# Regrouping the cross-attention K/V projections into 512-column halves, with new weight packing and PSUM bank assignment

A Trainium2 kernel in Tile, reviewed for correctness before it was run.

## The reference

~~~python
import math
import jax, jax.numpy as jnp
from jax import lax
import numpy as np
D_MODEL = 1024
BATCH = 1
SEQ = 512
DEPTH = 1
CHUNK = 64
QBLK = 128
MEM_LEN = 256
EPS = 1e-6
POOL_WIDTH = D_MODEL // 4
POOL_GROUPS = 4
POOL_GDIM = POOL_WIDTH // POOL_GROUPS
POOL_WINDOWS = (2, 4, 8, 16)
RWKV_WIDTH = D_MODEL // 4
RWKV_HEAD = 64
RWKV_HEADS = RWKV_WIDTH // RWKV_HEAD
D_DECAY_LORA = 64
D_AAA_LORA = 64
D_GATE_LORA = 128
RWKV_COLS = 3 * RWKV_WIDTH + D_DECAY_LORA + D_AAA_LORA + D_GATE_LORA
RWKV_SPLITS = tuple(int(i) for i in np.cumsum(
    [RWKV_WIDTH, RWKV_WIDTH, RWKV_WIDTH, D_DECAY_LORA, D_AAA_LORA]))
RWKV_GN_EPS = 64e-5
DIFF_WIDTH = D_MODEL // 2
DIFF_HEADS = 4
DIFF_VDIM = DIFF_WIDTH // DIFF_HEADS
DIFF_QK = DIFF_VDIM // 2
DIFF_COLS = 3 * DIFF_WIDTH
P_IN = POOL_WIDTH + RWKV_COLS + DIFF_COLS
XA_HEADS = 4
XA_HEAD = D_MODEL // XA_HEADS
D_FF = 2816
CONV_W = 3
kernel_name = "hybrid_pool_rwkv7_diffattn_streaming_encoder"
F32 = jnp.float32
def rms_normalize(x, eps=EPS):
    xf = x.astype(F32)
    return xf * lax.rsqrt(jnp.mean(xf * xf, axis=-1, keepdims=True) + eps)
def rmsnorm(x, g):
    return (rms_normalize(x) * g.astype(F32)).astype(x.dtype)
def shift_right(x, n=1):
    return jnp.pad(x, ((0, 0), (n, 0), (0, 0)))[:, :x.shape[1]]
def alibi_slopes(n_heads):
    return jnp.asarray(2.0 ** (-8.0 * (np.arange(n_heads) + 1) / n_heads), dtype=F32)
def pool_mixer(u, w_grp, scale):
    B, S, _ = u.shape
    ug = u.astype(F32).reshape(B, S, POOL_GROUPS, POOL_GDIM)
    t = jnp.arange(S)
    outs = []
    for gi, w in enumerate(POOL_WINDOWS):
        c = jnp.cumsum(ug[:, :, gi], axis=1)
        win_sum = c - shift_right(c, w)
        count = jnp.minimum(t + 1, w).astype(F32)[None, :, None]
        outs.append(win_sum / count - ug[:, :, gi])
    d = jnp.stack(outs, axis=2)
    y = jnp.einsum('bsgc,gcd->bsgd', d, w_grp.astype(F32))
    return (y.reshape(B, S, POOL_WIDTH) * scale.astype(F32)).astype(u.dtype)
def wkv7_scan(r, decay, k, v, a_vec, b_vec):
    B, S, H, N = r.shape
    def step(s, inp):
        r_t, w_t, k_t, v_t, a_t, b_t = inp
        sa = jnp.einsum('bhvk,bhk->bhv', s, a_t)
        s = (s * w_t[:, :, None, :] + sa[..., None] * b_t[:, :, None, :]
             + v_t[..., None] * k_t[:, :, None, :])
        y = jnp.einsum('bhvk,bhk->bhv', s, r_t)
        return s, y
    seq_first = lambda a: jnp.moveaxis(a, 1, 0)
    s0 = jnp.zeros((B, H, N, N), F32)
    _, ys = lax.scan(step, s0, (seq_first(r), seq_first(decay), seq_first(k),
                                seq_first(v), seq_first(a_vec), seq_first(b_vec)))
    return jnp.moveaxis(ys, 0, 1)
def rwkv7_mixer(z, mu, w0, w2, a0, a2, g2, k_k, k_a, r_k, ln_w, ln_b):
    B, S, _ = z.shape
    H, N = RWKV_HEADS, RWKV_HEAD
    zf = z.astype(F32)
    zm = zf + mu.astype(F32) * (shift_right(zf) - zf)
    r, k, v, wd, ad, gd = jnp.split(zm, RWKV_SPLITS, axis=-1)
    w = -jax.nn.softplus(-(w0 + jnp.tanh(wd) @ w2)) - 0.5
    a = jax.nn.sigmoid(a0 + ad @ a2)
    g = jax.nn.sigmoid(gd) @ g2
    heads = lambda t: t.reshape(B, S, H, N)
    r, w, k, v, a = heads(r), heads(w), heads(k), heads(v), heads(a)
    kk = k * k_k.astype(F32).reshape(H, N)
    kk = kk / jnp.maximum(jnp.sqrt(jnp.sum(kk * kk, -1, keepdims=True)), 1e-12)
    k = k * (1.0 + (a - 1.0) * k_a.astype(F32).reshape(H, N))
    decay = jnp.exp(-jnp.exp(w))
    y = wkv7_scan(r, decay, k, v, -kk, kk * a)
    mean = jnp.mean(y, -1, keepdims=True)
    var = jnp.mean(jnp.square(y - mean), -1, keepdims=True)
    y = ((y - mean) * lax.rsqrt(var + RWKV_GN_EPS)).reshape(B, S, RWKV_WIDTH)
    y = y * ln_w.astype(F32) + ln_b.astype(F32)
    bonus = jnp.sum(r * k * r_k.astype(F32), -1, keepdims=True) * v
    y = y + bonus.reshape(B, S, RWKV_WIDTH)
    return (y * g).astype(z.dtype)
def diff_attention(z, q_norm, k_norm, lq1, lk1, lq2, lk2, subln, lambda_init):
    B, S, _ = z.shape
    H = DIFF_HEADS
    q, k, v = jnp.split(z.astype(F32), 3, axis=-1)
    q = rms_normalize(q.reshape(B, S, H, 2, DIFF_QK)) * q_norm.astype(F32)
    k = rms_normalize(k.reshape(B, S, H, 2, DIFF_QK)) * k_norm.astype(F32)
    v = v.reshape(B, S, H, DIFF_VDIM)
    lam = (jnp.exp(jnp.sum(lq1.astype(F32) * lk1.astype(F32)))
           - jnp.exp(jnp.sum(lq2.astype(F32) * lk2.astype(F32))) + lambda_init)
    slopes = alibi_slopes(H)
    nblk = S // QBLK
    qb = q.reshape(B, nblk, QBLK, H, 2, DIFF_QK).transpose(1, 0, 2, 3, 4, 5)
    kpos = jnp.arange(S)
    kchunk = kpos // CHUNK
    scale = DIFF_QK ** -0.5
    def block(args):
        q_blk, start = args
        qpos = start + jnp.arange(QBLK)
        s = jnp.einsum('bqhcd,bkhcd->bhcqk', q_blk, k) * scale
        dist = jnp.abs(qpos[:, None] - kpos[None, :]).astype(F32)
        bias = -slopes[:, None, None, None] * dist
        visible = kchunk[None, :] <= (qpos // CHUNK)[:, None]
        s = jnp.where(visible, s + bias, -jnp.inf)
        p = jax.nn.softmax(s, axis=-1)
        p = p[:, :, 0] - lam * p[:, :, 1]
        return jnp.einsum('bhqk,bkhd->bqhd', p, v)
    starts = jnp.arange(nblk) * QBLK
    o = lax.map(block, (qb, starts))
    o = jnp.moveaxis(o, 0, 1).reshape(B, S, H, DIFF_VDIM)
    o = rms_normalize(o) * subln.astype(F32) * (1.0 - lambda_init)
    return o.reshape(B, S, DIFF_WIDTH).astype(z.dtype)
def memory_cross_attention(xn, memn, wq, wk, wv, wo, q_norm, k_norm):
    B, S, _ = xn.shape
    M = memn.shape[1]
    q = rms_normalize((xn @ wq).reshape(B, S, XA_HEADS, XA_HEAD)) * q_norm.astype(F32)
    k = rms_normalize((memn @ wk).reshape(B, M, XA_HEADS, XA_HEAD)) * k_norm.astype(F32)
    v = (memn @ wv).reshape(B, M, XA_HEADS, XA_HEAD).astype(F32)
    s = jnp.einsum('bshd,bmhd->bhsm', q, k) * (XA_HEAD ** -0.5)
    p = jax.nn.softmax(s, axis=-1)
    o = jnp.einsum('bhsm,bmhd->bshd', p, v).reshape(B, S, D_MODEL).astype(xn.dtype)
    return o @ wo
def conv_ffn(xn, w_up, conv_w, conv_b, w_down):
    h = xn @ w_up
    a, b = jnp.split(h, 2, axis=-1)
    rhs = conv_w.reshape(CONV_W, 1, D_FF).astype(a.dtype)
    c = lax.conv_general_dilated(a, rhs, window_strides=(1,), padding=[(CONV_W - 1, 0)],
                                 dimension_numbers=('NWC', 'WIO', 'NWC'),
                                 feature_group_count=D_FF) + conv_b
    return (jax.nn.gelu(c, approximate=False) * b) @ w_down
def setup_inputs(seed: int = 0) -> dict:
    key = jax.random.key(seed)
    ks = iter(jax.random.split(key, 40))
    nrm = lambda shape, s: jax.random.normal(next(ks), shape, F32) * s
    gain = lambda shape: 1.0 + 0.02 * jax.random.normal(next(ks), shape, F32)
    L = DEPTH
    return {
        "x": nrm((BATCH, SEQ, D_MODEL), 1.0),
        "mem": nrm((BATCH, MEM_LEN, D_MODEL), 1.0),
        "mix_norm_g": gain((L, D_MODEL)),
        "w_in": nrm((L, D_MODEL, P_IN), D_MODEL ** -0.5),
        "pool_w": nrm((L, POOL_GROUPS, POOL_GDIM, POOL_GDIM), POOL_GDIM ** -0.5),
        "pool_scale": gain((L, POOL_WIDTH)),
        "rwkv_mu": jax.random.uniform(next(ks), (L, RWKV_COLS), F32),
        "rwkv_w0": jax.random.uniform(next(ks), (L, RWKV_WIDTH), F32, -5.0, -1.0),
        "rwkv_w2": nrm((L, D_DECAY_LORA, RWKV_WIDTH), 0.5 * D_DECAY_LORA ** -0.5),
        "rwkv_a0": nrm((L, RWKV_WIDTH), 0.1),
        "rwkv_a2": nrm((L, D_AAA_LORA, RWKV_WIDTH), 0.5 * D_AAA_LORA ** -0.5),
        "rwkv_g2": nrm((L, D_GATE_LORA, RWKV_WIDTH), D_GATE_LORA ** -0.5),
        "rwkv_k_k": 0.85 + nrm((L, RWKV_WIDTH), 0.05),
        "rwkv_k_a": 1.0 + nrm((L, RWKV_WIDTH), 0.05),
        "rwkv_r_k": nrm((L, RWKV_HEADS, RWKV_HEAD), 0.1),
        "rwkv_ln_w": gain((L, RWKV_WIDTH)),
        "rwkv_ln_b": nrm((L, RWKV_WIDTH), 0.02),
        "diff_q_norm": gain((L, 2, DIFF_QK)),
        "diff_k_norm": gain((L, 2, DIFF_QK)),
        "diff_lq1": nrm((L, DIFF_QK), 0.1),
        "diff_lk1": nrm((L, DIFF_QK), 0.1),
        "diff_lq2": nrm((L, DIFF_QK), 0.1),
        "diff_lk2": nrm((L, DIFF_QK), 0.1),
        "diff_subln": gain((L, DIFF_VDIM)),
        "w_out": nrm((L, D_MODEL, D_MODEL), D_MODEL ** -0.5),
        "xa_norm_g": gain((L, D_MODEL)),
        "mem_norm_g": gain((L, D_MODEL)),
        "xa_wq": nrm((L, D_MODEL, D_MODEL), D_MODEL ** -0.5),
        "xa_wk": nrm((L, D_MODEL, D_MODEL), D_MODEL ** -0.5),
        "xa_wv": nrm((L, D_MODEL, D_MODEL), D_MODEL ** -0.5),
        "xa_wo": nrm((L, D_MODEL, D_MODEL), D_MODEL ** -0.5),
        "xa_q_norm": gain((L, XA_HEAD)),
        "xa_k_norm": gain((L, XA_HEAD)),
        "ffn_norm_g": gain((L, D_MODEL)),
        "ffn_w_up": nrm((L, D_MODEL, 2 * D_FF), D_MODEL ** -0.5),
        "ffn_conv_w": nrm((L, CONV_W, D_FF), CONV_W ** -0.5),
        "ffn_conv_b": nrm((L, D_FF), 0.02),
        "ffn_w_down": nrm((L, D_FF, D_MODEL), D_FF ** -0.5),
    }
def reference(x, mem, mix_norm_g, w_in, pool_w, pool_scale,
              rwkv_mu, rwkv_w0, rwkv_w2, rwkv_a0, rwkv_a2, rwkv_g2,
              rwkv_k_k, rwkv_k_a, rwkv_r_k, rwkv_ln_w, rwkv_ln_b,
              diff_q_norm, diff_k_norm, diff_lq1, diff_lk1, diff_lq2, diff_lk2, diff_subln,
              w_out, xa_norm_g, mem_norm_g, xa_wq, xa_wk, xa_wv, xa_wo, xa_q_norm, xa_k_norm,
              ffn_norm_g, ffn_w_up, ffn_conv_w, ffn_conv_b, ffn_w_down):
    h = x
    for l in range(DEPTH):
        lambda_init = 0.8 - 0.6 * math.exp(-0.3 * l)
        z = rmsnorm(h, mix_norm_g[l]) @ w_in[l]
        z_pool = z[..., :POOL_WIDTH]
        z_rwkv = z[..., POOL_WIDTH:POOL_WIDTH + RWKV_COLS]
        z_diff = z[..., POOL_WIDTH + RWKV_COLS:]
        y_pool = pool_mixer(z_pool, pool_w[l], pool_scale[l])
        y_rwkv = rwkv7_mixer(z_rwkv, rwkv_mu[l], rwkv_w0[l], rwkv_w2[l], rwkv_a0[l],
                             rwkv_a2[l], rwkv_g2[l], rwkv_k_k[l], rwkv_k_a[l],
                             rwkv_r_k[l], rwkv_ln_w[l], rwkv_ln_b[l])
        y_diff = diff_attention(z_diff, diff_q_norm[l], diff_k_norm[l], diff_lq1[l],
                                diff_lk1[l], diff_lq2[l], diff_lk2[l], diff_subln[l],
                                lambda_init)
        y = jnp.concatenate([y_pool, y_rwkv, y_diff], axis=-1)
        h = h + y @ w_out[l]
        h = h + memory_cross_attention(rmsnorm(h, xa_norm_g[l]), rmsnorm(mem, mem_norm_g[l]),
                                       xa_wq[l], xa_wk[l], xa_wv[l], xa_wo[l],
                                       xa_q_norm[l], xa_k_norm[l])
        h = h + conv_ffn(rmsnorm(h, ffn_norm_g[l]), ffn_w_up[l], ffn_conv_w[l],
                         ffn_conv_b[l], ffn_w_down[l])
    return h
_drawn_inputs = setup_inputs
def setup_inputs(seed=0):
    import zlib
    import numpy as np
    out = dict(_drawn_inputs(seed))
    spreads = {}
    factors = {'pool_scale': 6.931,
     'rwkv_w2': 8.0,
     'rwkv_a0': 5.871,
     'rwkv_k_k': 6.923,
     'rwkv_k_a': 4.497,
     'rwkv_ln_w': 8.0,
     'rwkv_ln_b': 8.0,
     'diff_q_norm': 5.9,
     'diff_k_norm': 6.265,
     'diff_lq1': 4.719,
     'diff_lk1': 6.959,
     'diff_lq2': 3.716,
     'diff_lk2': 6.397,
     'diff_subln': 5.241,
     'xa_norm_g': 8.0,
     'mem_norm_g': 8.0,
     'xa_q_norm': 8.0,
     'xa_k_norm': 8.0,
     'ffn_norm_g': 4.317,
     'ffn_conv_b': 6.006}
    for name, (base, spread) in spreads.items():
        noise = np.random.default_rng([zlib.crc32(name.encode()), seed]).standard_normal(out[name].shape)
        drawn = base * np.exp(spread * noise) if base else spread * noise
        out[name] = __import__('jax').numpy.asarray(drawn.astype(out[name].dtype))
    for name, factor in factors.items():
        out[name] = (out[name] * factor).astype(out[name].dtype)
    return out
~~~

## The kernel before

This version passed the check below.

Parts that the change does not touch are left out, as marked.

~~~python
import math
from contextlib import ExitStack
import numpy as np
import concourse.bass as bass
import concourse.tile as tile
from concourse import mybir
from concourse._compat import with_exitstack
F32 = mybir.dt.float32
F32R = mybir.dt.float32r
AF = mybir.ActivationFunctionType
ALU = mybir.AluOpType
AX = mybir.AxisListType
P = 128
S = 512
D = 1024
NK = D // P
M = 256
H = 4
C = 64
NC = S // C
FF = 2816
NF = FF // P
EPS = 1e-6
GN_EPS = 64e-5
CDEC = math.exp(-0.5)
LAMBDA_INIT = 0.8 - 0.6 * math.exp(0.0)
NEG = -1e30
_PCOLS = [("mix_norm_g", 8), ("xa_norm_g", 8), ("mem_norm_g", 8), ("ffn_norm_g", 8),
# ... lines 29 to 36 left out
NPC = _o
MC = {"pool_w": 0, "wa2": 256, "g2": 512, "lqk": 768}
NMC = 768 + 256
CC = {"ident": 0, "mask": 128, "bones": 256, "ones": 384, "cnt": 512, "invw": 544}
NCC = 546
def _consts():
    p = np.arange(P)
    c = np.zeros((P, NCC), np.float32)
    c[:, 0:128] = np.eye(P)
    j, t = (p % 64)[:, None], np.arange(64)[None, :]
    c[:, 128:192] = j <= t
    c[:, 192:256] = j < t
    same = (p[:, None] // 64) == (p[None, :] // 64)
    c[:, 256:384] = same
    c[:, 384:512] = 1.0
    w = np.array([[2, 8], [4, 16]], np.float32)[p // 64]
    c[:, 512:544] = (1.0 / np.minimum(np.arange(16)[None, None, :] + 1, w[:, :, None])).reshape(P, 32)
    c[:, 544:546] = 1.0 / w
    kl = np.broadcast_to(np.arange(S)[None, :] - 384, (P, S))
    b = -np.abs(p[:, None] - kl).astype(np.float32)
    b[(kl >= 64) & (p[:, None] < 64)] = NEG
    return c, np.ascontiguousarray(b)
def _pack(inputs):
    I = {k: np.asarray(v) for k, v in inputs.items()}
    f = {k: v[0] for k, v in I.items()}
    cols = []
    for n, w in _PCOLS:
        cols.append(f[n].reshape(w, P).T)
    pvec = np.concatenate(cols, 1)
    z64 = np.zeros((64, 64), np.float32)
    pw = f["pool_w"]
    pool = [np.block([[pw[2 * i], z64], [z64, pw[2 * i + 1]]]) for i in range(2)]
    wa2 = np.concatenate([f["rwkv_w2"], f["rwkv_a2"]], 0)
    lqk = np.concatenate([f["diff_lq1"], f["diff_lk1"], f["diff_lq2"], f["diff_lk2"]])
    pmat = np.concatenate(pool + [wa2, f["rwkv_g2"], np.tile(lqk[None], (P, 1))], 1)
    def fgroup(w, c0, ko):
        g = w[:, c0:c0 + 256].reshape(-1, P, 256)[list(ko)].transpose(1, 0, 2)
        return [g[:, 0:4].reshape(P, 1024), g[:, 4:8].reshape(P, 1024)]
    def tgroup(w):
        g = w.reshape(-1, P, 512).transpose(1, 0, 2)
        return [g[:, 2 * i:2 * i + 2].reshape(P, 1024) for i in range(g.shape[1] // 2)]
    def fpair(w, c0, c1, ko):
        a, b = fgroup(w, c0, ko), fgroup(w, c1, ko)
        return [a[0], b[0], a[1], b[1]]
    std = tuple(range(8))
    u = []
    wi = f["w_in"]
    for c0 in (1024, 256, 512, 768):
        u += fgroup(wi, c0, std)
    qk = [np.concatenate([wi[:, 1280 + c:1536 + c], wi[:, 1792 + c:2048 + c]], 1) for c in (0, 256)]
    one = lambda us: [[x] for x in us]
    kv = [fgroup(f[w], c0, std) for w in ("xa_wk", "xa_wv") for c0 in range(0, 1024, 256)]
    mix = {"A": one(tgroup(qk[0])), "V": one(tgroup(wi[:, 2304:2816])), "B": one(tgroup(qk[1])),
           "z": one(fgroup(wi, 0, std)),
           "K": kv,
           "w": one(fpair(f["w_out"], 0, 256, std) + fpair(f["w_out"], 512, 768, std))}
    for name in MIX:
        if name in mix:
            u += mix[name].pop(0)
    for w, ko in ((f["xa_wq"], std), (f["xa_wo"], std)):
        u += fpair(w, 0, 256, ko) + fpair(w, 512, 768, ko)
    for g in range(11):
        u += fpair(f["ffn_w_up"], g * 256, FF + g * 256, std)
    wd = f["ffn_w_down"].reshape(NF // 2, 2, P, 2, 512)
    wdown = np.stack([wd[:, 0, :, 0], wd[:, 0, :, 1], wd[:, 1, :, 1], wd[:, 1, :, 0]], 1)
    wpack = np.stack(u, 0)
    cst, bias = _consts()
    return {
        "xt": np.ascontiguousarray(I["x"][0].T),
        "memt": np.ascontiguousarray(I["mem"][0].T),
        "wp": np.ascontiguousarray(wpack),
        "wd": np.ascontiguousarray(wdown),
        "pvec": np.ascontiguousarray(pvec),
        "pmat": np.ascontiguousarray(pmat),
        "cst": cst,
        "bias": bias,
    }
WCFG = (3, 4, 5, 5, 2)
TB = {"xh": 8, "xl": 9, "d": 16, "r": 18, "t": 5, "b": 5, "p": 4, "kv": 8}
WARM = 8
XS, LAG = 4, 3
MIX = ("iiiAAiiAAiiViVVVtjztqsyuzsjsyjsoajcBBoamconBpucjpmmBucmuccqKssccsgKsqkkososoKseogKkfsq1Ken"
       "ossoKfsKxensofooxfxxfk2fnefxwxfxwKwwwxwww1H2QQQQRSQST1RT2STSQQQRSOTOSTORO21TOSOTSTXOOXXXXX"
       "XXN")
class _Weights:
    def __init__(self, tc, pool, wp, ahead, nraw, nhi, nlo, parts=1):
        self.tc, self.nc, self.pool, self.wp = tc, tc.nc, pool, wp
        self.ahead, self.nraw, self.nhi, self.nlo, self.parts = ahead, nraw, nhi, nlo, parts
# ... lines 125 to 127 left out
    def load(self):
        nc, m = self.nc, 1024 // self.parts
        i, j = divmod(self.next, self.parts)
        with self.tc.high_priority():
            raw = self.pool.tile([P, m], F32, name=f"wr{i}_{j}", tag="wraw", bufs=self.nraw)
            hi = self.pool.tile([P, m], F32R, name=f"wh{i}_{j}", tag="whi", bufs=self.nhi)
            lo = self.pool.tile([P, m], F32R, name=f"wl{i}_{j}", tag="wlo", bufs=self.nlo)
            dma = nc.sync.dma_start(raw, self.wp[i, :, j * m:(j + 1) * m]).ins
            nc.scalar.activation(hi, raw, AF.Copy)
            nc.vector.tensor_tensor(lo, raw, hi.bitcast(F32), ALU.subtract)
        self.got.setdefault(i, []).append((hi, lo))
        self.next += 1
        return dma
    def ensure(self, upto):
        while self.next < (min(upto, self.n - 1) + 1) * self.parts:
            self.load()
    def get(self, width):
        i = self.used
        self.used += 1
# ... lines 147 to 150 left out
def trunk_body(ctx: ExitStack, tc: tile.TileContext, A):
    nc = tc.nc
    xt, memt, out = A["xt"], A["memt"], A["out"]
    cp = ctx.enter_context(tc.tile_pool(name="cp", bufs=1))
    keep = ctx.enter_context(tc.tile_pool(name="keep", bufs=1))
    sbx = ExitStack()
    sb = sbx.enter_context(tc.tile_pool(name="sb", bufs=1))
    pp = ctx.enter_context(tc.tile_pool(name="pp", bufs=1, space=bass.MemoryType.PSUM))
    cnt = [0]
    def slot(tag, bufs, shape=(P, 512), dt=F32, nm=None):
        cnt[0] += 1
        pool = keep if tag in ("d", "t", "r", "rb") else sb
        return pool.tile(list(shape), dt, name=f"{nm or tag}_{cnt[0]}", tag=tag, bufs=bufs)
    def xh(dt=F32R, shape=(P, 512)):
        return slot("xh", TB["xh"], shape, dt)
    def xl(dt=F32R, shape=(P, 512)):
        return slot("xl", TB["xl"], shape, dt)
    def dsl(dt=F32, shape=(P, 512)):
        return slot("d", TB["d"], shape, dt)
# ... lines 170 to 175 left out
    def pslot(dt=F32R, shape=(P, 512)):
        return slot("p", TB["p"], shape, dt)
    def kvs(dt=F32, shape=(P, 512)):
        return slot("kv", TB["kv"], shape, dt)
    def small(role, shape, bufs=4):
        return slot("s_" + role, bufs, shape)
    def ps(tag, nm=None):
        cnt[0] += 1
        if tag in ("a0", "a1"):
            return pp.tile([P, 512], F32, name=f"{nm or 'ps'}_{cnt[0]}", tag=tag, bufs=1)
        return pp.tile([P, 512], F32, name=f"{nm or 'ps'}_{cnt[0]}", tag=tag, bufs=2)
    def pr(nm=None):
        return ps("pr", nm)
    def pd(nm=None):
        return ps("pd", nm)
    pre_el = []
    V, G, ACT, PE = nc.vector, nc.gpsimd, nc.scalar, nc.tensor
    mm = PE.matmul
    wz = sb.tile([P, 512], mybir.dt.bfloat16, name="wz")
    G.memset(wz, 0.0)
    pt = ps("pr", "warm")
    for _ in range(WARM):
        mm(pt, wz[:, 0:P], wz, start=True, stop=True)
    W = _Weights(tc, keep, A["wp"], *WCFG)
    pv = cp.tile([P, NPC], F32, name="pv")
    cs = cp.tile([P, NCC], F32, name="cs")
    pm = sb.tile([P, NMC], F32, name="pm")
# ... lines 203 to 205 left out
    def after(ins, earlier):
        tc.add_manual_dep(ins, earlier.name, mybir.DependencyInfo(
# ... lines 208 to 229 left out
    def cc(n, w=P):
        return cs[:, CC[n]:CC[n] + w]
    ident, ones = cc("ident"), cc("ones")
    mhalf = cp.tile([P, 8], F32, name="mhalf")
    G.memset(mhalf, -0.5)
    epst = cp.tile([P, 2], F32, name="epst")
    G.memset(epst[:, 0:1], EPS)
    G.memset(epst[:, 1:2], GN_EPS)
    def split(src, dhi, dlo, scale=None):
        if scale is None:
            ins = ACT.activation(dhi, src, AF.Copy)
            V.tensor_tensor(dlo, src, dhi.bitcast(F32), ALU.subtract)
        else:
            ins = ACT.activation(dhi, src, AF.Copy, scale=scale)
            V.scalar_tensor_tensor(dlo, src, scale, dhi.bitcast(F32), ALU.mult, ALU.subtract)
        return ins.ins
    sig_ins, el_ins = [], []
    def act_sg(*a, **k):
        sig_ins.append(ACT.activation(*a, **k).ins)
    def act_el(*a, **k):
        with tc.issue_after(pre_el[0]):
            el_ins.append(ACT.activation(*a, **k).ins)
    def mm3(out, lh, ll, rh, rl, start, stop):
        mm(out, lh, rh, start=start, stop=False)
        mm(out, lh, rl, start=False, stop=False)
        mm(out, ll, rh, start=False, stop=stop)
    def funit(pts, acts, ks, first, last):
        w = W.get(256)
        n = len(ks)
        order = ([(c, j) for c in range(2) for j in range(n)] if last
                 else [(c, j) for j in range(n) for c in range(2)])
        for c, j in order:
            ah, al = acts[ks[j]]
            sl = slice(c * P, (c + 1) * P)
            mm3(pts[c][:, 0:ah.shape[1]], w[j][0][:, sl], w[j][1][:, sl], ah, al,
                first and j == 0, last and j == n - 1)
    def fgroup(acts, evac, tags):
        pts = [ps(t) for t in tags]
        ks = range(8)
        funit(pts, acts, ks[0:4], True, False)
        funit(pts, acts, ks[4:8], False, True)
        for c in range(2):
            evac(c, pts[c])
    def tgroup(acts, nt, evac):
        pts = []
        def step(u):
# ... lines 276 to 289 left out
    def sumsq(tiles, n, alloc, eng=V, behind=()):
# ... lines 291 to 300 left out
        return tot
    def colsum(tot, n, tag="pr"):
        pt = ps(tag, "colsum")
        for i in range(n // P):
# ... lines 305 to 307 left out
    def rstd_cols(tot, n, nm, tag="pr"):
        nt = n // P
        ms = cp.tile([P, nt], F32, name=f"{nm}_ms")
        V.tensor_scalar(ms, colsum(tot, n, tag), 1.0 / D, EPS, ALU.mult, ALU.add)
        r = cp.tile([P, nt], F32, name=f"{nm}_rstd")
# ... lines 313 to 334 left out
    rs2 = cp.tile([P, 4], F32, name="rs2")
    V.scalar_tensor_tensor(rs2, rstd_x, 1.0 / 64, rstd_x, ALU.mult, ALU.mult)
    mu1 = cp.tile([P, 8], F32, name="mu1")
# ... lines 338 to 346 left out
    RA = [bs(F32, (P, NC, 128)) for _ in range(2)]
    VT = [rs() for _ in range(2)]
    KB = [bs(F32, (P, NC, 128)) for _ in range(2)]
# ... lines 350 to 367 left out
    pend = cp.tile([P, 2, NC], F32, name="pend")
# ... lines 369 to 416 left out
    AV = [rs(F32, (P, 2, H, 64)) for _ in range(4)]
# ... lines 418 to 451 left out
    TR, TA = [], ([], [])
    BK = []
    for q in range(4):
        pts = [pr("T"), pr("T")]
        for c in range(2):
            for p in range(2):
# ... lines 458 to 476 left out
    RT = [rs() for _ in range(2)]
    for p in range(2):
        ACT.activation(r3(RT[p]), RA[p][:, :, 0:64], AF.Copy)
    def trv(c, p):
        return TR[c // 2][:, 2 * (c % 2) + p]
# ... lines 482 to 484 left out
    for q in range(4):
        pt = pr("W0")
        p4 = pt.rearrange("p (c h v) -> p c h v", c=2, h=4)
        for c in range(2):
            for h in range(H):
                mm(p4[0:64, c, h, :], tav(2 * q + c, h)[64:128], AV[q][64:128, c, h, :],
                   start=True, stop=True)
        w0 = kvs(F32, (64, 2, H, 64))
        ACT.activation(w0, p4[0:64], AF.Copy)
        W0.append(w0)
    mraw = []
    for k in range(4):
        t = kvs(F32, (P, 2, M))
        nc.scalar.dma_start(t, memt[2 * k * P:(2 * k + 2) * P, :].rearrange("(a p) m -> p a m", p=P))
        mraw.append(t)
    inv = {}
    def inv_start():
        NT = bs(F32, (64, 32, 32))
        for q2 in range(2):
            for hh in range(2):
                for q in range(2):
# ... lines 506 to 508 left out
                    if q == 0:
                        G.tensor_copy(dst, src)
                    else:
                        ACT.activation(dst, src, AF.Copy)
        Mi = inv["M"] = bs(F32, (64, 32, 32))
        V.transpose(Mi.rearrange("p t j -> p (t j)"), NT.rearrange("p t s -> p (t s)"))
        inv["tmp"] = bs(F32, (64, 32, 32))
    def inv_rows(lo, hi):
        Mi, tmp = inv["M"], inv["tmp"]
        for j in range(lo, hi):
            n = 31 - j
            a0 = Mi[:, j + 1:32, j:j + 1].to_broadcast([64, n, j])
            a1 = Mi[:, j:j + 1, 0:j].to_broadcast([64, n, j])
            o = tmp[:, 0:n, 0:j]
            V.tensor_tensor(o, a0, a1, ALU.mult)
            V.tensor_tensor(Mi[:, j + 1:32, 0:j], Mi[:, j + 1:32, 0:j], o, ALU.add)
    Y, X1 = [], []
    def inv_end():
# ... lines 527 to 529 left out
        V.transpose(Yt.rearrange("p t s -> p (t s)"), Mi.rearrange("p t j -> p (t j)"))
        Y.extend(bs(F32, (64, 16, 64)) for _ in range(2))
        X1.append(bs(F32, (32, 32, 32)))
        V.transpose(X1[0].rearrange("p s c -> p c s"), Mi[0:32].rearrange("p t j -> p j t"))
        for i in range(2):
            G.memset(Y[i][32:64, :, 0:32], 0.0)
            for q in range(2):
                o = 32 * q
                ACT.activation(Y[i][o:o + 32, :, o:o + 32],
                               Yt[o:o + 32, :, 16 * i:16 * i + 16].rearrange("p t s -> p s t"), AF.Copy)
    qkn = {}
    def ev_qk(which):
        def f(t, pt):
            o = dsl()
            with tc.high_priority():
                ACT.activation(o, pt, AF.Copy)
            o3 = o.rearrange("p (g e) -> p g e", e=64)
            sq = ts()
            ACT.activation(sq, o, AF.Square)
            ms = small("ms", (P, 8))
            V.tensor_reduce(ms, sq.rearrange("p (g e) -> p g e", e=64), AX.X, ALU.add)
# ... lines 551 to 564 left out
    lam = cp.tile([P, 1], F32, name="lam")
    l2 = cp.tile([P, 2], F32, name="lam2")
# ... lines 567 to 573 left out
    gq = cp.tile([P, 8], F32, name="gq")
    for h in range(H):
        G.tensor_scalar(gq[:, 4 + h:5 + h], pcol("diff_q_norm"), 0.125 * 4.0 ** (h + 1), None, ALU.mult)
    G.tensor_scalar(gq[:, 1:2], pcol("diff_subln"), 1.0 - LAMBDA_INIT, None, ALU.mult)
    ydf, qks = [], {}
    qz = [[sb.tile([P, 512], F32R, name=f"qz{c}{i}", tag=f"qz{c}{i}", bufs=1) for i in range(2)]
# ... lines 580 to 583 left out
    def qk_t(h):
        hp, hl = h // 2, h % 2
        qk = None
        for w, gcol in ((0, gq[:, 4 + h:5 + h]), (1, pcol("diff_k_norm"))):
            pt = pd("qkT")
            for t in range(4):
                c0 = 256 * w + hl * P
                PE.transpose(pt[:, t * P:(t + 1) * P], qkn[hp, t][:, c0:c0 + P], ident)
            if w:
                hi, lo = dsl(F32R), dsl(F32R)
                split(pt, hi, lo, gcol)
                qk = (hi, lo)
            else:
                for c in range(2):
                    rows = slice(64 * c, 64 * c + 64)
                    split(pt[rows], qz[c][0][rows], qz[c][1][rows], gcol[rows])
        return qk
    po, sc0 = {}, {}
    def diff_s(h, i):
        qk = qks[h]
        n = P * (i + 1)
        nmx, Z, rz = small("nmx", (P, 2)), small("Z", (P, 2)), small("rz", (P, 2))
        sc = []
        for c in range(2):
            st = pr("S") if h == 0 else ps("b", "S")
            qs = slice(i * P, (i + 1) * P)
            mm3(st[:, 0:n], qz[c][0][:, qs], qz[c][1][:, qs], qk[0][:, 0:n], qk[1][:, 0:n], True, True)
            s = ts()
            V.tensor_tensor_reduce(s[:, 0:n], st[:, 0:n], bias[:, 384 - P * i:S],
                                   -(0.25 ** (h + 1)), 3e38, ALU.add, ALU.min, nmx[:, c:c + 1])
            sc.append(s)
        for c in range(2):
            act_el(sc[c][:, 0:n], sc[c][:, 0:n], AF.Exp, scale=-1.0, bias=nmx[:, c:c + 1],
                   accum_out=Z[:, c:c + 1])
        V.reciprocal(rz, Z)
        V.tensor_scalar(rz[:, 1:2], rz[:, 1:2], lam, None, ALU.mult)
        if i >= 2:
            ACT.activation(sc[1][:, 0:n], sc[1][:, 0:n], AF.Copy, scale=rz[:, 1:2])
        else:
            V.tensor_scalar(sc[1][:, 0:n], sc[1][:, 0:n], rz[:, 1:2], None, ALU.mult)
        V.scalar_tensor_tensor(sc[0][:, 0:n], sc[0][:, 0:n], rz[:, 0:1], sc[1][:, 0:n],
                               ALU.mult, ALU.subtract)
        sc0[h, i] = sc[0]
    def diff_o(h, pair, keys):
        if h not in po:
            po[h] = pd("o") if h == 0 else ps("a1", "o") if h == 1 else pr("o")
        pt, m, cols = pd("pT"), 0, []
        for b in keys:
            qs = [i for i in pair if i >= b]
            cols.append((b, m, qs[0] * P, len(qs) * P))
            for i in qs:
                PE.transpose(pt[:, m:m + P], sc0[h, i][:, b * P:(b + 1) * P], ident)
                m += P
        ph, pl = pslot(), pslot()
        split(pt[:, 0:m], ph[:, 0:m], pl[:, 0:m])
        hs = slice(h * P, (h + 1) * P)
        for b, c, q0, n in cols:
            mm3(po[h][:, q0:q0 + n], vd[b][0][:, hs], vd[b][1][:, hs], ph[:, c:c + n], pl[:, c:c + n],
                b == 0, b == pair[1])
    def diff_norm(h):
        y, iv = (slot("y", 1) if h == 0 else dsl()), ts()
        ACT.activation(iv, po[h], AF.Square)
        pt = pd("ss") if h < 2 else pr("ss")
        mm(pt, ones, iv, start=True, stop=True)
        iv = ts()
        act_el(iv, pt, AF.Ln, scale=1.0 / P, bias=epst[:, 0:1])
        act_el(iv, iv, AF.Exp, scale=-0.5)
        V.scalar_tensor_tensor(y, po[h], gq[:, 1:2], iv, ALU.mult, ALU.mult)
        ydf.append(y)
    TX, U0, ATs = [], [], []
    def tx(i):
        if i == 0:
            TX.append(bs(F32, (64, 32, 32)))
        pt = pr("TX")
        p3 = pt.rearrange("p (s t) -> p s t", t=32)
        for s in range(16):
            g = 16 * i + s
            mm(p3[32:64, s, :], tav(g // 4, g % 4)[0:32, 32:64], X1[0][0:32, g, :],
               start=True, stop=True)
        ACT.activation(TX[0][32:64, 16 * i:16 * i + 16, :], p3[32:64], AF.Copy)
    def y12(i):
        pt = pr("Y12")
        p3 = pt.rearrange("p (s t) -> p s t", t=32)
        for s in range(16):
            g = 16 * i + s
            mm(p3[0:32, s, :], TX[0][32:64, g, :], Y[i][32:64, s, 32:64], start=True, stop=True)
        ACT.activation(Y[i][0:32, :, 32:64], p3[0:32], AF.Copy)
    def u0(q):
        pt = pr("U0")
        p4 = pt.rearrange("p (c h v) -> p c h v", c=2, h=4)
        for c in range(2):
            for h in range(H):
                s = (2 * q + c) * 4 + h
                mm(p4[0:64, c, h, :], Y[s // 16][:, s % 16, :], W0[q][:, c, h, :],
                   start=True, stop=True)
        if q % 2 == 0:
            U0.append(bs(F32, (64, 4, H, 64)))
        ACT.activation(U0[-1][:, (2 * q) % 4:(2 * q) % 4 + 2], p4[0:64], AF.Copy)
    def at(q):
        if q == 0:
            ATs.append(sb.tile([P, 2 * NC * 64 + 64], F32, name="at", tag="at", bufs=1))
            G.memset(ATs[0][:, 2 * NC * 64:], 0.0)
        pt = pr("AT")
        p4 = pt.rearrange("p (c h t) -> p c h t", c=4, h=2)
        for c in range(4):
            for h in range(H):
                cg = 4 * q + c
                s = cg * 4 + h
                o = (h % 2) * 64
                mm(p4[o:o + 64, c, h // 2, :], AV[cg // 2][0:64, cg % 2, h, :],
                   Y[s // 16][:, s % 16, :], start=True, stop=True)
        ACT.activation(ATs[0][:, 512 * q:512 * q + 512], pt, AF.Copy)
    zp, zpt = [], []
    def z_pool(i):
        if i == 0:
            zpt.extend(ps("b") for _ in range(2))
            funit(zpt, xn, range(0, 4), True, False)
            return
        funit(zpt, xn, range(4, 8), False, True)
        for pt in zpt:
            u = slot("zp", 2)
            V.tensor_tensor(u, pt, rbx, ALU.mult)
            zp.append(u)
    mn, mtot = [], []
    rsm = cp.tile([P, 2], F32, name="rsm")
    rm = {}
    def mem_split(k):
        t = mraw[k]
        hi, lo = xh(F32R, (P, 2, M)), xh(F32R, (P, 2, M))
        for a in range(2):
            split(t[:, a], hi[:, a], lo[:, a], pcol("mem_norm_g", 2 * k + a))
            mn.append((hi[:, a], lo[:, a]))
    def mem_stats(k):
        if k == 4:
            rm[0] = rstd_cols(mtot[0], M, "m", "pd")
            V.scalar_tensor_tensor(rsm, rm[0], 1.0 / M, rm[0], ALU.mult, ALU.mult)
            return
        sq = ts(F32, (P, 2, M))
        ACT.activation(sq, mraw[k], AF.Square)
        if k == 0:
            mtot.append(slot("mtot", 1, (P, M)))
            G.tensor_tensor(mtot[0], sq[:, 0], sq[:, 1], ALU.add)
        else:
            G.tensor_tensor(mtot[0], mtot[0], sq[:, 0], ALU.add)
            G.tensor_tensor(mtot[0], mtot[0], sq[:, 1], ALU.add)
# ... lines 729 to 733 left out
    def chunk(c):
        q, cl = c // 2, c % 2
        if c == 0:
            yT.extend(rs() for _ in range(2))
        if c % 4 == 0:
            Shs.append(bs(F32, (P, 4, 2, P)))
        U = AV[q][0:64, cl]
        if c == 0:
            V.tensor_copy(U, U0[0][:, 0])
        else:
            pt = pr("U")
            for p in range(2):
                o = (2 * c + p) * 64
# ... lines 747 to 750 left out
        if c < NC - 1:
            dk = slot("dk", 2, (P, 2, P))
            G.tensor_tensor(dk, pend[:, :, c:c + 1].to_broadcast([P, 2, P]),
                            cpair.unsqueeze(1).to_broadcast([P, 2, P]), ALU.mult)
            pt = pr("S")
            p3 = pt.rearrange("p (h v) -> p h v", v=P)[:, 0:2]
            for p in range(2):
# ... lines 758 to 760 left out
            if c == 0:
                V.tensor_tensor(sview(1), p3, dk, ALU.mult)
            else:
                sd = slot("sd", 2, (P, 2, P))
                V.tensor_tensor(sd, p3, sview(c), ALU.add)
                V.tensor_tensor(sview(c + 1), sd, dk, ALU.mult)
        if c % 4 == 3:
            for p in range(2):
                ypt = pr("y")
                y4 = ypt.rearrange("p (c h t) -> p c h t", c=4, h=2)
                for c1 in range(c - 3, c + 1):
# ... lines 772 to 778 left out
                for hh in range(2):
                    o = hh * 64
                    ACT.activation(r3(yT[p])[o:o + 64, c - 3:c + 1, :], y4[o:o + 64, :, hh, :], AF.Copy)
    yrw = []
    def group_norm(p):
        pt = pr("gnm")
        mm(pt, cc("bones"), yT[p], start=True, stop=True)
        yc = rs()
        V.scalar_tensor_tensor(yc, pt, -1.0 / 64, yT[p], ALU.mult, ALU.add)
        sq = rs()
        ACT.activation(sq, yc, AF.Square)
        pt = pr("gnv")
        mm(pt, cc("bones"), sq, start=True, stop=True)
        iv = rs()
        act_el(iv, pt, AF.Ln, scale=1.0 / 64, bias=epst[:, 1:2])
        act_el(iv, iv, AF.Exp, scale=-0.5)
        V.tensor_tensor(yc, yc, iv, ALU.mult)
        ACT.activation(yc, yc, AF.Identity, scale=pcol("rwkv_ln_w", p), bias=pcol("rwkv_ln_b", p))
        V.tensor_tensor(yc, yc, bonus[p], ALU.add)
        pt = pr("gate")
        mm(pt, pm[:, MC["g2"] + p * P:MC["g2"] + (p + 1) * P], lora["g"], start=True, stop=True)
        V.tensor_tensor(yc, yc, pt, ALU.mult)
        yrw.append(yc)
    ypl = []
    def win(dst, src, d, rows=slice(0, P)):
        G.tensor_tensor(dst[rows, d:S], src[rows, d:S], src[rows, 0:S - d], ALU.add)
        G.tensor_copy(dst[rows, 0:d], src[rows, 0:d])
    def pool_half(i):
        u = zp[i]
        up = slice(64, P)
        b0, b1 = kvs(), kvs()
        if i == 0:
            win(b0, u, 1)
            win(b1, b0, 2, up)
            G.tensor_copy(b0[up], b1[up])
        else:
            win(b0, u, 1)
            win(b1, b0, 2)
            win(b0, b1, 4)
            win(b1, b0, 8, up)
            G.tensor_copy(b0[up], b1[up])
        t16 = small("t16", (P, 16), 2)
        G.tensor_tensor(t16, b0[:, 0:16], cs[:, CC["cnt"] + 16 * i:CC["cnt"] + 16 * i + 16],
                        ALU.mult)
        V.scalar_tensor_tensor(b1, b0, cs[:, CC["invw"] + i:CC["invw"] + i + 1], u,
                               ALU.mult, ALU.subtract)
        G.tensor_tensor(b1[:, 0:16], t16, u[:, 0:16], ALU.subtract)
        pt = pd("pool")
        mm(pt, pm[:, i * P:(i + 1) * P], b1, start=True, stop=True)
        ACT.activation(u, pt, AF.Copy, scale=pcol("pool_scale", i))
        ypl.append(u)
    def mgroup(tag="a0"):
        pt = ps(tag)
        for u in range(2):
            w = W.get(M)
            for j in range(4):
                for t in range(2):
                    k = 4 * u + j
                    ah, al = mn[k]
                    sl = slice(t * P, (t + 1) * P)
                    mm3(pt[:, t * M:(t + 1) * M], ah[:, sl], al[:, sl], w[j][0], w[j][1],
                        k == 0 and t == 0, k == 7 and t == 1)
        return pt.rearrange("p (t m) -> p t m", t=2)
    KTr, Vr, kr = [], [], {}
    def k_rows(h):
        pt = mgroup()
        kr[h] = kvs(F32, (P, 2, M))
        ACT.activation(kr[h], pt, AF.Copy)
    def k_norm(h):
        k, kq = kr[h], kvs(F32, (P, 2, M))
        ss, r = small("kss", (P, 2)), small("kr", (P, 2))
        for t in range(2):
            ACT.activation(kq[:, t], k[:, t], AF.Square, accum_out=ss[:, t:t + 1])
        V.tensor_tensor(ss, ss, rsm, ALU.mult)
        V.tensor_scalar(ss, ss, EPS, None, ALU.add)
        G.tensor_tensor(r, ss, mhalf[:, 0:2], ALU.pow)
        V.tensor_tensor(r, r, rm[0], ALU.mult)
        for t in range(2):
            V.tensor_scalar(k[:, t], k[:, t], r[:, t:t + 1], None, ALU.mult)
    def k_t(h):
        k = kr.pop(h)
        pt = ps("a0", "kT")
        p4 = pt.rearrange("p (j m) -> p j m", j=2)
        for t in range(2):
            for j in range(2):
                PE.transpose(p4[:, j, t * P:(t + 1) * P], k[:, t, j * P:(j + 1) * P], ident)
        kt = xl(F32, (P, 2, M))
        for j in range(2):
            ACT.activation(kt[:, j], p4[:, j], AF.Copy, scale=pcol("xa_k_norm", j))
        KTr.append(kt)
    def v_rows(h):
        pt = mgroup("pd" if h == H - 1 else "a0")
        v = xl(F32, (P, 2, M))
        for t in range(2):
            ACT.activation(v[:, t], pt[:, t], AF.Copy, scale=rm[0][:, t:t + 1])
        Vr.append(v)
    steps = {
        "i": [inv_start] + [lambda a=a: inv_rows(a, a + 5) for a in range(1, 31, 5)] + [inv_end],
        "A": tgroup(xn, 4, ev_qk(0)), "V": tgroup(xn, 4, ev_v2), "B": tgroup(xn, 4, ev_qk(1)),
        "t": [lambda i=i: tx(i) for i in range(2)], "y": [lambda i=i: y12(i) for i in range(2)],
        "u": [lambda q=q: u0(q) for q in range(4)], "a": [lambda q=q: at(q) for q in range(2)],
        "z": [lambda i=i: z_pool(i) for i in range(2)],
        "m": [lambda k=k: mem_split(k) for k in range(4)],
        "j": [lambda k=k: mem_stats(k) for k in range(5)],
        "c": [lambda c=c: chunk(c) for c in range(NC)],
        "g": [lambda p=p: group_norm(p) for p in range(2)],
        "p": [lambda i=i: pool_half(i) for i in range(2)],
        "K": [lambda h=h: k_rows(h) for h in range(H)] + [lambda h=h: v_rows(h) for h in range(H)],
        "k": [lambda h=h: k_norm(h) for h in range(H)],
        "e": [lambda h=h: k_t(h) for h in range(H)],
        "q": [lambda h=h: qks.update({h: qk_t(h)}) for h in range(H)],
        "s": [lambda h=h, i=i: diff_s(h, i) for h in range(H) for i in range(4)],
        "o": [lambda h=h, b=b: diff_o(h, *b) for h in range(H) for b in (((0, 1), (0, 1)), ((2, 3), (0, 1)), ((2, 3), (2, 3)))],
        "n": [lambda h=h: diff_norm(h) for h in range(H)],
        "f": [lambda k=k: feat(k) for k in range(8)],
    }
    feats = {}
    def feat(k):
        y = ypl[k] if k < 2 else yrw[k - 2] if k < 4 else ydf[k - 4]
        hi, lo = rs(F32R), rs(F32R)
        split(y, hi, lo)
        feats[k] = (hi, lo)
    def fpair_steps(acts, evac):
        pts = []
        def step(u):
            if u == 0:
                pts.extend(ps(t) for t in ("a0", "a1", "b", "b"))
            g = 2 * (u % 2)
            funit(pts[g:g + 2], acts, range(4 * (u // 2), 4 * (u // 2) + 4), u < 2, u >= 2)
            if u >= 2:
                for c in (g, g + 1):
                    evac(c, pts[c])
# ... lines 911 to 925 left out
    rs21 = cp.tile([P, 4], F32, name="rs21")
    gx = cp.tile([P, 2], F32, name="gx")
    G.tensor_scalar(gx, pv[:, PC["xa_q_norm"]:PC["xa_q_norm"] + 2], 1.0 / 16, None, ALU.mult)
    r1 = {}
    def h1_stats():
# ... lines 931 to 933 left out
    def k_split(h):
        kt = bs(F32R, (P, 2, 2, M))
        split(KTr[h], kt[:, 0], kt[:, 1])
        KT[h] = (kt[:, 0], kt[:, 1])
    def v_split(h):
        hi, lo = rs(F32R, (P, 2, M)), rs(F32R, (P, 2, M))
        split(Vr[h], hi, lo)
        Vm[h] = (hi, lo)
    def ev_q(base):
        def f(c, pt):
            hi, lo = rs(F32R), rs(F32R)
            split(pt, hi, lo, gx[:, c % 2:c % 2 + 1])
            sq = ts()
            ACT.activation(sq, pt, AF.Square)
            qs[base + c] = (hi, lo, sq)
        return f
    def q_stats(h):
# ... lines 951 to 954 left out
        r = small("qr", (P, 4))
        V.tensor_scalar(ms, ms, EPS, None, ALU.add)
        G.tensor_tensor(r, ms, mhalf[:, 0:4], ALU.pow)
        V.tensor_tensor(r, r, r1[0], ALU.mult)
        qr[h] = r
    ptx, ex = {}, {}
    def cross_s(h, tp):
        r, qq, (kh, kl) = qr[h], (qs[2 * h], qs[2 * h + 1]), KT[h]
        pt = pr("Sx")
        p3 = pt.rearrange("p (t m) -> p t m", t=2)
        for t in range(2):
            sl = slice((2 * tp + t) * P, (2 * tp + t + 1) * P)
            for j in range(2):
                mm3(p3[:, t, :], qq[j][0][:, sl], qq[j][1][:, sl], kh[:, j], kl[:, j],
                    j == 0, j == 1)
        mx, Z, rz = small("nmx", (P, 2)), small("Z", (P, 2)), small("rz", (P, 2))
# ... lines 971 to 973 left out
        for t in range(2):
            act_el(e[:, t], p3[:, t, :], AF.Exp, scale=r[:, 2 * tp + t:2 * tp + t + 1],
                   bias=mx[:, t:t + 1], accum_out=Z[:, t:t + 1])
        V.reciprocal(rz, Z)
        for t in range(2):
            V.tensor_scalar(e[:, t], e[:, t], rz[:, t:t + 1], None, ALU.mult)
        ex[h, tp] = e
    def cross_t(h, tp):
        if tp == 0:
            pa = pslot if h % 2 == 0 else kvs
            ptx[h] = [pa(F32R), pa(F32R)], [pa(F32R), pa(F32R)]
        e = ex.pop((h, tp))
        pt = pd("pTx")
        p4 = pt.rearrange("p (b t q) -> p b t q", b=2, t=2)
        for t in range(2):
            for b in range(2):
                PE.transpose(p4[:, b, t, :], e[:, t, b * P:(b + 1) * P], ident)
        ob = pt.rearrange("p (b q) -> p b q", b=2)
        sl = slice(2 * tp * P, (2 * tp + 2) * P)
        for b in range(2):
            split(ob[:, b], ptx[h][0][b][:, sl], ptx[h][1][b][:, sl])
    def cross_o(h, j):
        pt = pd("ox")
        for b in range(2):
            vh, vl = Vm[h]
            sl = slice(j * P, (j + 1) * P)
            mm3(pt, vh[:, b, sl], vl[:, b, sl], ptx[h][0][b], ptx[h][1][b], b == 0, b == 1)
        hi, lo = (xl(), xl()) if h < 2 else (dsl(F32R), dsl(F32R))
        split(pt, hi, lo)
        on[2 * h + j] = (hi, lo)
# ... lines 1004 to 1038 left out
    s2 = ctx.enter_context(tc.tile_pool(name="s2", bufs=1, reuse_waits="tile"))
    NG = NF // 2
    def t2(tag, bufs, shape, dt=F32):
        cnt[0] += 1
        return s2.tile(list(shape), dt, name=f"{tag}_{cnt[0]}", tag=tag, bufs=bufs)
# ... lines 1044 to 1071 left out
    BLK = {"11": 0, "12": 1, "22": 2, "21": 3}
    NEED = {1: ("11",), 6: ("11", "12", "22"), 7: ("12", "22"), 5: (), 2: ("21",), 4: ("21",), 3: ("22",)}
    wr, wt, wx, nxt = {}, {}, {}, {"load": 0, "prep": 0}
    def wring(tag, bufs, dt=F32):
        cnt[0] += 1
        return keep.tile([P, 512], dt, name=f"{tag}d_{cnt[0]}", tag=tag, bufs=bufs)
# ... lines 1078 to 1084 left out
    def wprep(n):
        p, k = seq[n]
        R = lambda b: wr[n >= len(seq1), k, b]
# ... lines 1088 to 1162 left out
    X = {1: [ps("pr") for _ in range(2)], 6: [ps("pd") for _ in range(2)],
         7: [ps("a0"), ps("a1")], 5: [ps("b") for _ in range(2)]}
    X[2], X[4], X[3] = X[1], X[7], X[5]
    OPN = {1: (op1, 0), 5: (op1, 1), 6: (op1, 2), 7: (op1, 3), 2: (op2, 0), 4: (op2, 1), 3: (op2, 2)}
# ... lines 1167 to 1220 left out
def kernel(**inputs):
# ... lines 1222 to 1226 left out
    for n, a in arrays.items():
        feed[f"in_{n}_dram"] = a
        A[n] = nc.dram_tensor(f"in_{n}_dram", a.shape, F32, kind="ExternalInput").ap()
    A["out"] = nc.dram_tensor("out_0_dram", (S, D), F32, kind="ExternalOutput").ap()
# ... lines 1231 to 1235 left out
~~~

## The change

The memory K and V projections are computed two heads at a time, so each matmul streams 512 weight columns instead of 256 and the number of matmuls and stationary loads falls by half. Weights are repacked with `tgroup` into four units per half, and each half is spread over two consecutive `K` steps that accumulate in two full PSUM banks. Bank tags move to make room: `a0` and `a1` serve the K halves and the first V half, the last V half and the K transposes use `pd`, and head 1 of the differential attention accumulates in `pr`. The step order `MIX` is kept.

~~~diff
--- before.py
+++ after.py
@@ -84,9 +84,13 @@
     for c0 in (1024, 256, 512, 768):
         u += fgroup(wi, c0, std)
     qk = [np.concatenate([wi[:, 1280 + c:1536 + c], wi[:, 1792 + c:2048 + c]], 1) for c in (0, 256)]
     one = lambda us: [[x] for x in us]
-    kv = [fgroup(f[w], c0, std) for w in ("xa_wk", "xa_wv") for c0 in range(0, 1024, 256)]
+    kv = []
+    for w in ("xa_wk", "xa_wv"):
+        for c0 in (0, 512):
+            us = tgroup(f[w][:, c0:c0 + 512])
+            kv += [us[0:2], us[2:4]]
     mix = {"A": one(tgroup(qk[0])), "V": one(tgroup(wi[:, 2304:2816])), "B": one(tgroup(qk[1])),
            "z": one(fgroup(wi, 0, std)),
            "K": kv,
            "w": one(fpair(f["w_out"], 0, 256, std) + fpair(f["w_out"], 512, 768, std))}
@@ -625,9 +629,9 @@
                                ALU.mult, ALU.subtract)
         sc0[h, i] = sc[0]
     def diff_o(h, pair, keys):
         if h not in po:
-            po[h] = pd("o") if h == 0 else ps("a1", "o") if h == 1 else pr("o")
+            po[h] = pd("o") if h == 0 else pr("o")
         pt, m, cols = pd("pT"), 0, []
         for b in keys:
             qs = [i for i in pair if i >= b]
             cols.append((b, m, qs[0] * P, len(qs) * P))
@@ -826,53 +830,61 @@
         pt = pd("pool")
         mm(pt, pm[:, i * P:(i + 1) * P], b1, start=True, stop=True)
         ACT.activation(u, pt, AF.Copy, scale=pcol("pool_scale", i))
         ypl.append(u)
-    def mgroup(tag="a0"):
-        pt = ps(tag)
+    mpt = []
+    def mgroup(i, tags):
+        if i % 2 == 0:
+            mpt[:] = [ps(t, "kv") for t in tags]
         for u in range(2):
-            w = W.get(M)
-            for j in range(4):
-                for t in range(2):
-                    k = 4 * u + j
-                    ah, al = mn[k]
-                    sl = slice(t * P, (t + 1) * P)
-                    mm3(pt[:, t * M:(t + 1) * M], ah[:, sl], al[:, sl], w[j][0], w[j][1],
-                        k == 0 and t == 0, k == 7 and t == 1)
-        return pt.rearrange("p (t m) -> p t m", t=2)
+            w = W.get(512)
+            last = i % 2 and u
+            for t, j in ([(t, j) for t in range(2) for j in range(2)] if last
+                         else [(t, j) for j in range(2) for t in range(2)]):
+                k = 4 * (i % 2) + 2 * u + j
+                ah, al = mn[k]
+                sl = slice(t * P, (t + 1) * P)
+                mm3(mpt[t], ah[:, sl], al[:, sl], w[j][0], w[j][1], k == 0, k == 7)
     KTr, Vr, kr = [], [], {}
-    def k_rows(h):
-        pt = mgroup()
-        kr[h] = kvs(F32, (P, 2, M))
-        ACT.activation(kr[h], pt, AF.Copy)
+    def k_rows(i):
+        mgroup(i, ("a0", "a1"))
+        if i % 2:
+            kt = [kvs() for _ in range(2)]
+            for t in range(2):
+                ACT.activation(kt[t], mpt[t], AF.Copy)
+            for h in (i - 1, i):
+                kr[h] = [x[:, (h % 2) * M:(h % 2 + 1) * M] for x in kt]
     def k_norm(h):
         k, kq = kr[h], kvs(F32, (P, 2, M))
         ss, r = small("kss", (P, 2)), small("kr", (P, 2))
         for t in range(2):
-            ACT.activation(kq[:, t], k[:, t], AF.Square, accum_out=ss[:, t:t + 1])
+            ACT.activation(kq[:, t], k[t], AF.Square, accum_out=ss[:, t:t + 1])
         V.tensor_tensor(ss, ss, rsm, ALU.mult)
         V.tensor_scalar(ss, ss, EPS, None, ALU.add)
         G.tensor_tensor(r, ss, mhalf[:, 0:2], ALU.pow)
         V.tensor_tensor(r, r, rm[0], ALU.mult)
         for t in range(2):
-            V.tensor_scalar(k[:, t], k[:, t], r[:, t:t + 1], None, ALU.mult)
+            V.tensor_scalar(k[t], k[t], r[:, t:t + 1], None, ALU.mult)
     def k_t(h):
         k = kr.pop(h)
-        pt = ps("a0", "kT")
+        pt = pd("kT")
         p4 = pt.rearrange("p (j m) -> p j m", j=2)
         for t in range(2):
             for j in range(2):
-                PE.transpose(p4[:, j, t * P:(t + 1) * P], k[:, t, j * P:(j + 1) * P], ident)
+                PE.transpose(p4[:, j, t * P:(t + 1) * P], k[t][:, j * P:(j + 1) * P], ident)
         kt = xl(F32, (P, 2, M))
         for j in range(2):
             ACT.activation(kt[:, j], p4[:, j], AF.Copy, scale=pcol("xa_k_norm", j))
         KTr.append(kt)
-    def v_rows(h):
-        pt = mgroup("pd" if h == H - 1 else "a0")
-        v = xl(F32, (P, 2, M))
-        for t in range(2):
-            ACT.activation(v[:, t], pt[:, t], AF.Copy, scale=rm[0][:, t:t + 1])
-        Vr.append(v)
+    def v_rows(i):
+        mgroup(i, ("a0", "a1") if i < 2 else ("pd", "pd"))
+        if i % 2:
+            v = [xl(F32, (P, 2, M)) for _ in range(2)]
+            for t in range(2):
+                for h in range(2):
+                    ACT.activation(v[h][:, t], mpt[t][:, h * M:(h + 1) * M], AF.Copy,
+                                   scale=rm[0][:, t:t + 1])
+            Vr.extend(v)
     steps = {
         "i": [inv_start] + [lambda a=a: inv_rows(a, a + 5) for a in range(1, 31, 5)] + [inv_end],
         "A": tgroup(xn, 4, ev_qk(0)), "V": tgroup(xn, 4, ev_v2), "B": tgroup(xn, 4, ev_qk(1)),
         "t": [lambda i=i: tx(i) for i in range(2)], "y": [lambda i=i: y12(i) for i in range(2)],
~~~

## The check

The check is the build for the chip, then a run in the instruction-level simulator with its race detector on. The run must end, and the outputs must be finite and agree with the reference within bounds. The ways it can end:

A. it passes
B. a data race: two accesses to the same memory (SBUF, PSUM or DRAM) that nothing orders, a PSUM bank conflict among them
C. a semaphore race: a wait that different increments can meet, or an increment or clear that is not ordered with a wait and can change what the wait sees
D. deadlock or hang: instructions wait on each other for ever, whether the build finds the cycle, the simulator stops, or the run times out
E. NaN or inf turns up in an output or on the way
F. wrong values: finite, but they differ from the reference by more than the check allows
G. a read of memory that was never written or still holds another tile's data, or an access out of bounds
H. the build refuses the kernel: no space, an operand or instruction that the hardware rules do not allow, or a check of the builder such as low-precision accumulation
I. the chip stops the program with an error

## The review, before the run

**Packing and indices.** `tgroup(f[w][:, c0:c0 + 512])` gives four units of two k-tiles each, and `kv += [us[0:2], us[2:4]]` yields eight entries for the eight `K` letters. In `mgroup`, `k = 4 * (i % 2) + 2 * u + j` runs 0..7 over an even/odd pair, so it matches. `W.get(512)` is read at `w[0]` and `w[1]`. Safe.

**Accumulation.** Each `mpt[t]` is a whole [128, 512] fp32 bank, the one-bank limit in the Trainium skill's PSUM page. `start` is set only at k == 0 and `stop` only at k == 7, with one group per bank. This is cleaner than the old shared bank. Safe.

**Python order.** `kr[0]` and `kr[1]` exist after K1, before `kk`. `kr[2]` and `kr[3]` exist after K3, before the later `k` letters. `rm[0]` is set by the fifth `j`, before any V step. The first V pair exists after K5. The four `1` and four `2` letters look like `k_split` and `v_split`; on that reading the first `2` needs only that pair. Safe.

**Slots of `kv`.** The new `kt` pairs and `kq` tiles stay within 8. Safe.

**`pr`, two banks.** `po[1]` now lives there from the fourth `o` to the second `n`, and `po[2]` from the seventh `o`. Between them the second `g` wants `pr("gnm")` and must wait for `diff_norm(1)`. That norm takes `pd("ss")`, not `pr`, and needs nothing from `g`, so it can be scheduled ahead. `n` for h = 2 needs one `pr` beside `po[2]`, which is available once `gate` is released. Slower, but closed.

**`a0`/`a1`.** K0–K1, K2–K3 and K4–K5 each open and close the pair. The w_out steps take both banks after K5. Safe.

**`pd`, two banks: least trust.** `mgroup(i, ("a0", "a1") if i < 2 else ("pd", "pd"))` takes both `pd` banks at K6 (`v_rows(2)`). It reads them only at K7 (`v_rows(3)`). The steps between are `x e n s o f o o x f x x f k 2 f n e f x w x f x w`. They hold two `e` (heads 2 and 3) and three `o`, and all five ask for `pd`: `pt = pd("kT")` and `pd("pT")`. None can get a bank until K7's copies have read one of the `mpt` tiles.

Can K7 run ahead of them?
- Its weights come after those of two `w` steps in a 5-deep ring, so those two must run first.
- They appear to need only feats 0..3, plus `a0`, `a1` and the two `b` banks.
- `b` needs the 16th `s`. Its two `t` tiles fit beside the three held `sc0` tiles (3 + 2 = 5).
- The K7 matmuls are therefore reachable.

K7's evacuation is not. It writes `v = [xl(F32, (P, 2, M)) ...]`, and `k_t` writes `kt = xl(F32, (P, 2, M))` under the same tag. First writes of tag `xl` follow code order: KT0, KT1, V0, V1, KT2, KT3, V2, V3. So V2 cannot be written before KT2 and KT3.
- KT2 is copied from `pd("kT")`, which waits for an `mpt` bank.
- Both `mpt` banks wait for the copies into V2 and V3.
- Those copies wait for KT2 and KT3.

This is a cycle. The nine `xl` slots do not help, because the obstacle is order, not count. In the old code each `mgroup` opened and closed within one step, so `v_rows(3)` held its `pd` bank only briefly and `k_t` used `a0`. The builder should report the cycle when it allocates slots.

**Races and numerics.** Tile generates the waits. The product terms and the k order are unchanged. No new unwritten reads were found.

Chances: A 9%, B 1%, C 1%, D 83%, E 1%, F 2%, G 1%, H 2%, I 0%.

Forecast: D

## The result

The version deadlocked.

~~~text
DeadlockException: Deadlock detected!
Tile kT_491_2935 (needed by I-2936, InstMatmult from kernel.py::873) is waiting for a slot of tag 'pd' of pool 'pp' (bufs=2); all of that tag's slots are held by kv_488_2883, kv_489_2884.
Tile t_503_2965 (needed by I-2966, InstCustomDveAnt from kernel.py::616) is waiting for a slot of tag 't' of pool 'keep' (bufs=5); all of that tag's slots are held by t_464_2755, t_471_2776, t_485_2869, t_490_2933, t_501_2959.
Tile ps_542_3080 (needed by I-3140, InstMatmult from kernel.py::257) is waiting for a slot of tag 'b' of pool 'pp' (bufs=2); all of that tag's slots are held by S_502_2961, ps_541_3079.
Tile wh42_0_3186 (needed by I-3189, InstActivation from kernel.py::140) is waiting for a slot of tag 'whi' of pool 'keep' (bufs=5); all of that tag's slots are held by wh37_0_2886, wh37_1_2892, wh40_1_3132, wh41_0_3162, wh41_1_3168.
Tile wr44_0_3263 (needed by I-3266, InstDMACopy from kernel.py::139) is waiting for a slot of tag 'wraw' of pool 'keep' (bufs=4); all of that tag's slots are held by wr42_0_3185, wr42_1_3191, wr43_0_3215, wr43_1_3221.
If the tiles on a line above must be live at the same time, raise bufs= for their tag or give some of them another tag.
  line 1243, in kernel: with tile.TileContext(nc, schedule_with_timeline_sim=True) as tc:
~~~

## The repair

A later version passed the same check. Against the failing version:

~~~diff
--- before.py
+++ after.py
@@ -114,19 +114,19 @@
         "pmat": np.ascontiguousarray(pmat),
         "cst": cst,
         "bias": bias,
     }
 WCFG = (3, 4, 5, 5, 2)
 TB = {"xh": 8, "xl": 9, "d": 16, "r": 18, "t": 5, "b": 5, "p": 4, "kv": 8}
 WARM = 8
 XS, LAG = 4, 3
 MIX = ("iiiAAiiAAiiViVVVtjztqsyuzsjsyjsoajcBBoamconBpucjpmmBucmuccqKssccsgKsqkkososoKseogKkfsq1Ken"
-       "ossoKfsKxensofooxfxxfk2fnefxwxfxwKwwwxwww1H2QQQQRSQST1RT2STSQQQRSOTOSTORO21TOSOTSTXOOXXXXX"
+       "ossoKfsxensofooxfxxfKk2fnefxKwxfxwwwwxwww1H2QQQQRSQST1RT2STSQQQRSOTOSTORO21TOSOTSTXOOXXXXX"
        "XXN")
 class _Weights:
     def __init__(self, tc, pool, wp, ahead, nraw, nhi, nlo, parts=1):
         self.tc, self.nc, self.pool, self.wp = tc, tc.nc, pool, wp
         self.ahead, self.nraw, self.nhi, self.nlo, self.parts = ahead, nraw, nhi, nlo, parts
         self.n = wp.shape[0]
         self.next = self.used = 0
         self.got = {}
     def load(self):
@@ -870,19 +870,19 @@
         p4 = pt.rearrange("p (j m) -> p j m", j=2)
         for t in range(2):
             for j in range(2):
                 PE.transpose(p4[:, j, t * P:(t + 1) * P], k[t][:, j * P:(j + 1) * P], ident)
         kt = xl(F32, (P, 2, M))
         for j in range(2):
             ACT.activation(kt[:, j], p4[:, j], AF.Copy, scale=pcol("xa_k_norm", j))
         KTr.append(kt)
     def v_rows(i):
-        mgroup(i, ("a0", "a1") if i < 2 else ("pd", "pd"))
+        mgroup(i, ("a0", "a1"))
         if i % 2:
             v = [xl(F32, (P, 2, M)) for _ in range(2)]
             for t in range(2):
                 for h in range(2):
                     ACT.activation(v[h][:, t], mpt[t][:, h * M:(h + 1) * M], AF.Copy,
                                    scale=rm[0][:, t:t + 1])
             Vr.extend(v)
     steps = {
         "i": [inv_start] + [lambda a=a: inv_rows(a, a + 5) for a in range(1, 31, 5)] + [inv_end],
~~~

## Which parts matter

Each of these was run through the same check:

- only the part of the repair at lines 123 to 123 (from `"ossoKfsKxensofooxfxxfk2fnefxwxfxwKwwwxwww1H2QQQQRSQST1RT2STSQQQRSOTOS`) of the failing version: deadlocked, as before
- only the part of the repair at lines 879 to 879 (from `mgroup(i, ("a0", "a1") if i < 2 else ("pd", "pd"))`) of the failing version: passed the check

## Why

**The fault.** `mgroup(i, ("a0", "a1") if i < 2 else ("pd", "pd"))` makes `v_rows(2)` take both banks of tag `pd`. They are read only in `v_rows(3)`, a whole `K` step later. `k_t` now also asks for `pd`, through `pt = pd("kT")`, and `diff_o` does so through `pt, m, cols = pd("pT"), 0, []`. Before the change, each `K` step opened its bank in `mgroup` and evacuated it before the step ended.

**Counting out the message.** `MIX` holds the seventh `K` (`v_rows(2)`) before `x`, `e`, `n`, `s`, and the eighth (`v_rows(3)`) much later. The shared counter gives the names:
- The step before the seventh `K` is the 15th `s`, whose last four tiles are 484 to 487.
- `kv_488` and `kv_489` follow, and `t_490` is the `x` step.
- `kT_491` is therefore the third `e`, `k_t(2)`.

**The cycle, in code order.** The holder, `v_rows(2)`, comes first; the waiter, `k_t(2)`, comes next; the holder's only readers, the copies in `v_rows(3)`, come last.
- The transposes of `k_t(2)` wait for `kv_488` and `kv_489`.
- Those tiles wait for copies into `v = [xl(F32, (P, 2, M)) for _ in range(2)]`.
- `k_t(2)` and `k_t(3)` write earlier tiles of the same tag, through `kt = xl(F32, (P, 2, M))`. Tiles of one tag are first written in code order, so the copies wait for the transposes.

**Support from the weight ring.** Counting units through `_pack` and `MIX`, the eighth `K` uses units 38 and 39. Tag `whi` is held by units 37, 40 and 41. Units 38 and 39 were first written before 40 and are no longer held, so the matmuls of `v_rows(3)` had been placed. Only the evacuation was stuck. No `xl` line is printed, which fits an obstacle of order rather than of space.

**The other lines are consequences.**
- `t_464`, `t_471` and `t_485` are three `sc0` tiles of head 3, waiting for a `diff_o` that needs `pd`.
- With `t_490` and `t_501` they fill tag `t`, so `t_503` cannot be written and `S_502` is not read.
- `ps_542` then lacks a `b` bank, unit 37 stays held, and the weight rings fill.

Raising `bufs` on `t` or on the weight rings would not touch the cause (not run).

**The repair.** The change to `mgroup(i, ("a0", "a1"))` passed alone, so it is sufficient. The held pair moves to banks that neither `k_t` nor `diff_o` wants. `kT` and `pT` can run, KT2 and KT3 are written, and V2 and V3 follow. This removes the cycle rather than hiding it. In the unrepaired order the first `w` asks for `a0` and `a1` before the eighth `K`. Those tiles simply wait for the copies, which do not depend on them: that version passed.

The `MIX` line alone deadlocked. It moves the three `diff_o` steps out of the held interval, but `k2fnefx` still lies between the two `K` letters. Its `e` is `k_t(3)`, which needs `pd` and precedes V2 and V3 in `xl`. That line is not needed for the check. It also moves the last `K` ahead of the `w` steps; its effect on speed is not shown.

**Not settled.** The `xl` edge is inferred from the code and the allocation order; no run gave the V tiles their own tag. The exact message of the `MIX`-only run is not shown, nor is the code of step `x`.

## On a chip

The build stops with `DeadlockException`, so no program reaches a chip and nothing can go wrong there. If the same order of waits were written by hand, the engines would wait for ever: the Trainium skill's page on debugging hangs names an unsatisfiable set of dependencies as a cause of kernel hangs. No run on a chip is shown.

## The review in hindsight

The forecast and the cause were right. The deciding step was to ask what lies between the opening and the reading of the `pd` pair, and then to see that `k_t` and `v_rows` write the same tag: "So V2 cannot be written before KT2 and KT3." The message names exactly the first waiter and holders it predicted.

Two supporting steps were wrong. "Its weights come after those of two `w` steps in a 5-deep ring, so those two must run first" treats the ring as strictly first in, first out on release. The message shows unit 37, the second `w`, still held after units 38 and 39 had come and gone. First writes follow code order, but any released slot can be taken, so the later matmuls passed the blocked ones.

"Its two `t` tiles fit beside the three held `sc0` tiles (3 + 2 = 5)" also failed, because `t_490` from step `x` held one of the two remaining slots. The code of that step is left out, so the count could not have been closed. Neither slip affected the conclusion that the matmuls of `v_rows(3)` can run and their copies cannot.

## What to carry to other kernels

When a change stretches a PSUM accumulation from one scheduled step over two, list every step between the opening and the last reader, and check which of them ask for the same bank tag. Then check the output side: if the evacuation writes a tag that one of those blocked steps writes earlier in code, free slots do not help, because first writes of one tag keep code order. Thinning out the steps in between is not enough while one such step remains; here the reordering alone still deadlocked, and moving the pair to other banks passed.
